# A change to a kernel

A Trainium2 kernel in raw Bass. Each change is traced through the code before it is run; then its result is given, and at the end why.

## The inputs

From the reference program:

~~~python
D_MODEL = 1024
BATCH = 1
SEQ = 2048
DEPTH = 1
DEC_BATCH = 8
DEC_SEQ = 1
PAST_LEN = 2048
PAGE_SIZE = 128
N_MIXERS = 4
W_GROUP = D_MODEL // N_MIXERS
D_MIX = N_MIXERS * W_GROUP
SC_WIDTH = 3
SSD_HEADS = 4
SSD_HEAD_DIM = W_GROUP // SSD_HEADS
SSD_GROUPS = 2
SSD_STATE = 128
SSD_CONV = 4
SSD_CHUNK = 128
SSD_CONV_DIM = W_GROUP + 2 * SSD_GROUPS * SSD_STATE
CF_WIDTH = 31
NSA_HEADS = 4
NSA_HEAD_DIM = W_GROUP // NSA_HEADS
CMP_STRIDE = 16
CMP_BLOCK = 2 * CMP_STRIDE
CMP_HIDDEN = 128
SEL_BLOCK = 64
SEL_TOPN = 16
SEL_LOCAL = 2
WINDOW = 512
Q_BLOCK = 128
KV_SLOTS = 4
NEG = -1e30
EPS = 1e-6
SPLITS = (W_GROUP, W_GROUP, W_GROUP, W_GROUP,
          W_GROUP, SSD_CONV_DIM, SSD_HEADS,
          2 * W_GROUP, W_GROUP,
          W_GROUP, 6 * NSA_HEAD_DIM, W_GROUP, 3 * NSA_HEADS)
D_IN = sum(SPLITS)
kernel_name = 'hymba_sconv_ssd_conformer_nsa_step'
~~~

The reference program's inputs, by name, type and shape:

~~~text
x_prompt: float32 [1, 2048, 1024]
x_sample: float32 [8, 1, 1024]
cache_kv: float32 [1, 160, 128, 4, 64]
cache_win: float32 [1, 8, 512, 2, 64]
state_sconv: float32 [1, 8, 2, 256]
state_ssm_conv: float32 [1, 8, 3, 768]
state_ssm: float32 [1, 8, 4, 64, 128]
state_cconv: float32 [1, 8, 30, 256]
page_table: int32 [8, 16]
c_prompt: float32 [1, 1024]
c_sample: float32 [8, 1024]
norm_g: float32 [1, 1024]
w_ada: float32 [1, 1024, 3072]
b_ada: float32 [1, 3072]
w_in: float32 [1, 1024, 3728]
w_out: float32 [1, 1024, 1024]
sc_w: float32 [1, 3, 256]
ssd_conv_w: float32 [1, 4, 768]
ssd_conv_b: float32 [1, 768]
ssd_dt_bias: float32 [1, 4]
ssd_A_log: float32 [1, 4]
ssd_D: float32 [1, 4]
ssd_norm_g: float32 [1, 256]
cf_w: float32 [1, 31, 256]
cf_b: float32 [1, 256]
cf_ln_g: float32 [1, 256]
cf_ln_b: float32 [1, 256]
q_g: float32 [1, 64]
k_g: float32 [1, 3, 64]
cmp_pe: float32 [1, 2, 32, 64]
cmp_w1: float32 [1, 2, 32, 64, 128]
cmp_b1: float32 [1, 2, 128]
cmp_w2: float32 [1, 2, 128, 64]
cmp_b2: float32 [1, 2, 64]
~~~

## The kernel

This version passes the check below. Parts that the changes do not touch are left out, as marked.

~~~python
from contextlib import ExitStack
import concourse.bass as bass
from concourse import mybir
F32 = mybir.dt.float32
I32 = mybir.dt.int32
ALU = mybir.AluOpType
ACT = mybir.ActivationFunctionType
AX = mybir.AxisListType
P = 128
D = 1024
KT = D // P
W = 256
T = 2048
NC = T // P
NS = 8
# ... lines 16 to 21 left out
H, HD = 4, 64
PAST = 2048
PAGES = PAST // P
NCMP = T // 16 - 1
NBLK = T // 64
# ... lines 27 to 29 left out
SCALE = HD ** -0.5
# ... lines 31 to 48 left out
        self.io = io
def chain(eng, sem):
    count = [0]
    def link(ins):
        count[0] += 1
        ins.then_inc(sem, 1)
        eng.wait_ge(sem, count[0])
# ... lines 56 to 61 left out
        def sb(name, shape, dt=F32):
            return ctx.enter_context(nc.sbuf_tensor(name, shape, dt))
# ... lines 64 to 228 left out
        last = m.matmul(out, k.ones[:, :], src[j], start=(j == 0), stop=(j == 1))
# ... lines 230 to 281 left out
        late = near[p + NU] if p < LATE_SLOTS else []
        busy.append(sum(load.get(s[0], 0) for s in near[p] + late) + (0 if UNITS[p].startswith("tm") else 1.3)
                    + (0.8 if UNITS[p][0:2] in ("gu", "ac", "ab") else 0))
# ... lines 285 to 291 left out
        first, done = done, min(len(taps), done + room[p])
# ... lines 293 to 329 left out
        at = 4 * u + 2 * pair + half
# ... lines 331 to 334 left out
def stage_trunk(nc, k, sem):
# ... lines 336 to 357 left out
        elif step[0] in ("fill", "qA"):
            bank3.append(step)
        elif step[0] in ("cA", "cB", "bA"):
# ... lines 361 to 366 left out
    with ExitStack() as ctx:
        def sb(name, shape, dt=F32):
            return ctx.enter_context(nc.sbuf_tensor(name, shape, dt))
        hl = k.h_lo
        with nc.sbuf_tensor("h_hi", [P, KT, GT], FR) as hh:
# ... lines 372 to 385 left out
        ao, first = h32[:, 0, :], h32[:, 1, :]
# ... lines 387 to 420 left out
        late_in = [sem(f"late_pages{b}") for b in range(NPB)]
# ... lines 422 to 1164 left out
def stage_gather(nc, k, sem):
    NQ = 1 + NS
    NB = NPB
    PAIRS = T // 2
    PADC = KCF - 1
    M = NCMP
# ... lines 1171 to 1180 left out
    after = EARLY_TURNS
# ... lines 1182 to 1198 left out
    with ExitStack() as ctx:
        def sb(name, shape, dt=F32):
            return ctx.enter_context(nc.sbuf_tensor(name, shape, dt))
# ... lines 1202 to 1215 left out
        st = sb("kc_st", [P, 3, NQ])
        rows = sb("m_rows", [NS, NSROW])
# ... lines 1218 to 1224 left out
        prod = sb("m_prod", [P, NS, PADC])
# ... lines 1226 to 1245 left out
        late_in = [sem(f"late_pages{b}") for b in range(NB)]
# ... lines 1247 to 1256 left out
        def _(sp):
            for i in range(2):
                first = stage_rows[i].start
# ... lines 1260 to 1317 left out
        def _(pe):
            m = nc.tensor
            def turn(t):
                kind, q, b4 = turns[t]
# ... lines 1322 to 1347 left out
            def bias(n):
# ... lines 1349 to 1354 left out
            def first_layer(gi, n):
                qs = groups[gi]
# ... lines 1357 to 1465 left out
        def raw_copy(copy, t):
            kind, q, b4 = turns[t]
# ... lines 1468 to 1470 left out
            for i in range(2):
                for half in range(2):
                    src = bank[i * HD:(i + 1) * HD, :].rearrange(order_in, t=2, j=8)[:, half]
# ... lines 1474 to 1483 left out
        def _(act):
# ... lines 1485 to 1506 left out
            def mix(slot):
# ... lines 1508 to 1546 left out
                elif slot == 16:
                    act.wait_ge(z["out"], 1)
                    for j in range(2):
                        b = PB + j * PB_ROWS
                        last = a.activation(accs[:, j, :], accs[:, j, :], ACT.Silu, bias=k.par[:, b + B_LNB:b + B_LNB + 1],
                                            scale=k.par[:, b + B_LNG:b + B_LNG + 1])
# ... lines 1553 to 1581 left out
        def _(dve):
# ... lines 1583 to 1596 left out
            def stage():
                dve.wait_ge(z["blk_in"], 64)
                for i, kk in enumerate(k.keys):
                    for n, size in ((0, NBLK), (NBLK, 2)):
                        r = slice(HD + n, HD + n + size)
                        src = slice(stage_rows[i].start + n, stage_rows[i].start + n + size)
# ... lines 1603 to 1611 left out
            def spread_b(n):
                j, half = divmod(n, 2)
# ... lines 1614 to 1623 left out
            def x_conv():
                x0 = tile("x0")
                for q in range(4):
                    for j in range(6):
                        at = PA + j * PA_ROWS + (3, 0, 1, 2)[q]
# ... lines 1629 to 1683 left out
            def grow(n):
                j, half = divmod(n, 2)
# ... lines 1686 to 1690 left out
            def read(n):
                j, half = divmod(n, 2)
# ... lines 1693 to 1821 left out
FREE = 8
def stage_choice(nc, k, sem):
    M = NCMP
    with ExitStack() as ctx:
        def sb(name, shape, dt=F32):
            return ctx.enter_context(nc.sbuf_tensor(name, shape, dt))
        qf, cs, pcT = sb("qf", [HD, 3, H, P]), sb("cs", [P, 3, H, P]), sb("pcT", [P, 2, H, P])
        mx = sb("mx", [P, 3, 16])
        NP = NC - FREE
        imp, m8 = sb("imp", [P, NP, NBLK]), sb("m8", [P, NP, 16])
# ... lines 1832 to 1834 left out
        q_in = [sem(f"choice_q{n}") for n in range(3)]
# ... lines 1836 to 1843 left out
        def _(pe):
            m = nc.tensor
            def scores(b):
                pe.wait_ge(q_in[b % 3], 16 * (b // 3 + 1))
                if b >= 2:
                    pe.wait_ge(z["masked"], b - 1)
                for h in range(H):
                    last = m.matmul(k.ps[:, 2 + b % 2, h * P:h * P + M], qf[:, b % 3, h, :], k.kcT[:, 0, 0:M], start=True, stop=True)
                last.then_inc(z["sc_done"], 1)
# ... lines 1853 to 1875 left out
        def _(act):
            def exps(b):
                act.wait_ge(z["masked"], b + 1)
                for h in range(H):
                    last = nc.scalar.activation(cs[:, b % 3, h, 0:M], cs[:, b % 3, h, 0:M], ACT.Exp, scale=SCALE,
                                                bias=mx[:, b % 3, h:h + 1], accum_out=mx[:, b % 3, 8 + h:9 + h])
                last.then_inc(z["exp_done"], 1)
            def probs(b):
# ... lines 1884 to 1886 left out
                nc.scalar.copy(pcT[0:M, b % 2].rearrange("p h q -> p (h q)"), k.ps[0:M, 4 + b % 2, :]).then_inc(z["p_cp"], 1)
            def share(b):
# ... lines 1889 to 1899 left out
        def _(dve):
# ... lines 1901 to 1907 left out
            def mask(b):
# ... lines 1909 to 1917 left out
                v.tensor_scalar(mx[:, b % 3, 0:4], mx[:, b % 3, 0:4], -1e20, -SCALE, ALU.max, ALU.mult).then_inc(z["masked"], 1)
            def normalise(b):
# ... lines 1920 to 1925 left out
                if b >= FREE:
                    dve.wait_ge(z["probs"], b + 1)
                    v.tensor_reduce(k.pg[:, b - FREE, 1:1 + M], c.rearrange("p h c -> p c h"), AX.X, ALU.add).then_inc(z["seen"], 1)
# ... lines 1929 to 1932 left out
            def at(o):
# ... lines 1934 to 1961 left out
def stage_attention(nc, k, sem):
# ... lines 1963 to 1973 left out
    for qb in range(NC):
        mine = tiles_of(qb)
        units = units_of(qb + 1) if qb + 1 < NC else []
        first, last, ready = (1, len(mine) - 4, len(mine) - 2) if len(mine) >= 6 else (0, len(mine) - 1, len(mine) - 1)
        done = 0
        for n, (kind, t) in enumerate(mine):
# ... lines 1980 to 1989 left out
            if units:
                if n == 0:
                    order.append(("q", qb + 1))
                upto = 0 if n < first else min(len(units), len(units) * (n - first + 1) // (last - first + 1))
# ... lines 1994 to 1998 left out
    with ExitStack() as ctx:
        def sb(name, shape, dt=F32):
            return ctx.enter_context(nc.sbuf_tensor(name, shape, dt))
# ... lines 2002 to 2014 left out
        q_in = [sem("a_q0"), sem("a_q1")]
# ... lines 2016 to 2022 left out
        def _(sp):
            for qb in range(NC):
                if qb >= 2:
                    sp.wait_ge(z["q_done"], qb - 1)
                for half in range(2):
                    sp.dma_start(q_raw[half * HD:(half + 1) * HD, qb % 2, :].rearrange("d (h t) -> d h t", h=H),
                                 k.q_dram[:, :, qb * P:(qb + 1) * P].rearrange("j (e d) t -> d (j e) t", d=HD)).then_inc(q_in[qb % 2], 16)
                if qb % 4 == 3:
                    n = EARLY[qb // 4]
                    landed = sem(f"early_pages{n}")
# ... lines 2033 to 2035 left out
        def _(pe):
# ... lines 2037 to 2039 left out
            def scores(i):
                qb, kind, t, first, _ = tiles[i]
                if i >= NST:
                    pe.wait_ge(z["exp_done"], i - NST + 1)
                if first and kind == "sel":
                    pe.wait_ge(z["misc_rd"], misc_at["shift", qb])
                masked, both = k.keys[0 if kind == "sel" else 1]
                R = HD + NBLK + 2
                c, bank = slice(t * P, (t + 1) * P), k.ps[:, i % NST, :]
                low = kind == "win" and t == qb - 4
                m.matmul(bank, masked[0:R, c], qhi[0:R, qb % 2, :], start=True, stop=False)
                last = m.matmul(bank, both[:, c], qboth[:, qb % 2, :], start=False, stop=not (low or t == qb))
                if low or t == qb:
                    last = m.matmul(bank, id_b[:, :], (lowT_b if low else upper_b)[:, :], start=False, stop=True)
                last.then_inc(z["st_done"], 1)
            def values(i):
                if i < 0:
                    return
                qb, kind, t, first, end = tiles[i]
# ... lines 2059 to 2062 left out
                m.matmul(k.ps[0:VW, 5 + b, :], k.va[:, t, b, :], pT[:, i % NPT].rearrange("p h q -> p (h q)"),
                         start=first, stop=end).then_inc(z["pv_done"], 1)
# ... lines 2065 to 2102 left out
            for what, n in order:
                if what == "tile":
                    scores(n)
# ... lines 2106 to 2113 left out
        def _(act):
            act.wait_ge(z["ready"], 4)
            for what, n in order:
                if what == "tile":
# ... lines 2118 to 2120 left out
                    nc.scalar.activation(pT[:, n % NPT].rearrange("p h q -> p (h q)"), k.ps[:, n % NST, :], ACT.Exp,
                                         scale=SCALE).then_inc(z["exp_done"], 1)
                elif what in ("evac_sel", "evac_win"):
# ... lines 2124 to 2127 left out
                    nc.scalar.copy(oT[:, b, :], k.ps[0:VW, 5 + b, :]).then_inc(z[what], 1)
                elif what == "q":
                    if n >= 2:
                        act.wait_ge(z["st_done"], last_tile[n - 2] + 1)
                    nc.scalar.copy(qhi[HD:HD + NBLK, n % 2, :].rearrange("b (h q) -> b h q", h=H),
                                   k.biasT[HD:HD + NBLK, n * P:(n + 1) * P].rearrange("p (o q) -> p o q", o=1).broadcast_to([NBLK, H, P])
                                   ).then_inc(z["bias_in"], 1)
        @block.vector
        def _(dve):
# ... lines 2137 to 2144 left out
            def misc(step, qb):
                bank = k.ps[:, MISC, :]
                if step == "shift":
                    ns, nw = (qb + 4) // 4, (qb - max(0, qb - 4) + 4) // 4
                    for b, n in ((0, ns), (1, nw)):
                        last = v.tensor_reduce(shift[:, :, b], part_max[:, b, :, 0:n], AX.X, ALU.max)
# ... lines 2151 to 2153 left out
                if step == "shift":
                    r = slice(HD + NBLK, HD + NBLK + 2)
                    ins = v.tensor_copy(qhi[r, qb % 2, :], bank[0:2, :])
                elif step in ("part_sel", "part_win"):
# ... lines 2158 to 2160 left out
                    link(v.reciprocal(wgt[:, b, :], o[:, :, HD]))
# ... lines 2162 to 2164 left out
                else:
                    y = [k.dg[:, j, qb * P:(qb + 1) * P] for j in range(2)]
# ... lines 2167 to 2176 left out
            def queries(qb):
                dve.wait_ge(q_in[qb % 2], 32 * (qb // 2 + 1))
# ... lines 2179 to 2183 left out
                v.tensor_tensor(qboth[low, qb % 2, :], q_raw[low, qb % 2, :], qhi[low, qb % 2, :].bitcast(F32),
                                ALU.subtract).then_inc(z["q_done"], 1)
            for what, n in order:
# ... lines 2187 to 2190 left out
                elif what[0] == "max":
                    _, kind, h, a, b, col = what
                    i = count["mu"]
                    count["mu"] += 1
                    dve.wait_ge(z["mu_done"], i + 1)
                    c = part_max[:, 0 if kind == "sel" else 1, h, col:col + 1]
                    v.tensor_reduce(c, k.ps[:, 3 + i % 2, 0:(b - a) * P], AX.X, ALU.max).then_inc(z["mu_read"], 1)
                    if kind == "sel" and h == H - 1 and b == n + 1:
                        dve.wait_ge(z["mu_read"], i + 1)
# ... lines 2200 to 2205 stand in the diff
    eng.dma_start(sample_page(k, n, g), k.io["cache_kv"][0, bass.DynSlice(i, 1), :, 2:4, :].rearrange("o p s d -> (o p) (s d)")).then_inc(landed, 16)
def choose_blocks(link, v, score, spare, out, m8, chosen):
    link(v.max(m8[:, 0:8], score))
    link(v.match_replace(spare, m8[:, 0:8], score, -3e38))
    link(v.max(m8[:, 8:16], spare))
    link(v.match_replace(out, m8[:, 8:16], spare, -3e38))
    v.tensor_scalar(score, out, -2e38, NEG, ALU.is_gt, ALU.mult).then_inc(chosen, 1)
def stage_sample_attention(nc, k, sem):
    M, Q = NCMP, NS * H
    GW = 4
# ... lines 2216 to 2228 stand in the diff
        snew = sb("snew", [P, 2, Q])
        scT, pc, pcT = sb("scT", [P, Q]), sb("pc_s", [Q, P]), sb("pcT_s", [P, Q])
# ... lines 2231 to 2280 stand in the diff
            for i in range(NWO):
                load_w_out(k, sp, i, sem(f"w_out_in{i}"))
            for t in range(2):
# ... lines 2284 to 2293 stand in the diff
            link = chain(pool, z["pick"])
            link(g.memset(pick8[:, :], 1.0))
            link(g.affine_select(out=pick8[:, :], in_=pick8[:, :], pattern=[[-4, NS]], compare_op=ALU.is_ge, fill=0.0, base=0, channel_multiplier=1))
            link(g.affine_select(out=pick8[:, :], in_=pick8[:, :], pattern=[[4, NS]], compare_op=ALU.is_ge, fill=0.0, base=3, channel_multiplier=-1))
            fetch(pool, 1)
        @block.tensor
# ... lines 2300 to 2428 stand in the diff
            def at(o):
                return pg[:, 1 + o:1 + o + 4 * (NBLK - 1) + 1:4]
            b = sc[:, 0, 0:NBLK]
            link(v.scalar_tensor_tensor(out=b, in0=at(-1), scalar=0.5, in1=at(0), op0=ALU.mult, op1=ALU.add))
            link(v.tensor_tensor(b, b, at(1), ALU.add))
            link(v.tensor_tensor(b, b, at(2), ALU.add))
            link(v.scalar_tensor_tensor(out=b, in0=at(3), scalar=0.5, in1=b, op0=ALU.mult, op1=ALU.add))
# ... lines 2436 to 2492 stand in the diff
                last = v.tensor_copy(o_ch[r, h // 2, :], o3[:, :, h])
            last.then_inc(z["och"], 1)
            dve.wait_ge(z["och"], 1)
            for j in range(2):
                y = k.ys[:, 6 + j, :]
                v.tensor_tensor(y, y, o_ch[:, j, :], ALU.mult)
NWO = 4
ROW = {0: 2, 1: 3, 2: 0, 3: 1, 4: 4, 5: 5, 6: 6, 7: 7}
def load_w_out(k, eng, i, landed):
    eng.dma_start(k.x_in[:, i % NWO, :], k.io["w_out"][0, ROW[i] * P:(ROW[i] + 1) * P, :]).then_inc(landed, 16)
def y_tiles(k, t):
    return k.w_raw[:, 0:2 * 6 * P].rearrange("p (b j c) -> p b j c", b=2, j=6)[:, t % 2]
def load_y(k, eng, t, landed):
    eng.dma_start(y_tiles(k, t), k.y_dram[0:6, :, t * P:(t + 1) * P].rearrange("j p t -> p j t")).then_inc(landed, 16)
def stage_output(nc, k, sem):
    FR = mybir.dt.float32r
    NR = 3
    with ExitStack() as ctx:
        def sb(name, shape, dt=FR):
            return ctx.enter_context(nc.sbuf_tensor(name, shape, dt))
# ... lines 2513 to 2519 left out
        names = "w_hi_done w_split y_hi_done y_split mm gated added".split()
# ... lines 2521 to 2526 left out
        rows = [P] * NC + [NS]
        y_in = [sem(f"o_y{i}") for i in range(2)]
        def split(t):
            if t == NC:
                return ((k.ys[:, :, :], 0, KT),)
            return ((y_tiles(k, t), 0, 6), (k.dg[:, :, t * P:(t + 1) * P], 6, KT))
# ... lines 2533 to 2538 left out
        def _(sp):
            def load_x(t):
                src = k.io["x_prompt"][0, t * P:(t + 1) * P, :] if t < NC else k.io["x_sample"][:, 0, :]
                sp.dma_start(x_in[0:rows[t], t % NR, :], src).then_inc(x_r[t % NR], 16)
# ... lines 2543 to 2549 left out
            for t in range(NC + 1):
                sp.wait_ge(z["added"], t + 1)
                dst = k.io["y_prompt"][0, t * P:(t + 1) * P, :] if t < NC else k.io["y_sample"][:, 0, :]
                sp.dma_start(dst, y_out[0:rows[t], t % NR, :]).then_inc(out_r[t % NR], 16)
# ... lines 2554 to 2558 left out
        def _(act):
            def hi_y(t):
                if t >= 2:
                    act.wait_ge(z["mm"], t - 1)
                r = rows[t]
# ... lines 2564 to 2567 left out
                for src, a, b in split(t):
                    last = nc.scalar.copy(y_hi[:, t % 2, a:b, 0:r], src)
                last.then_inc(z["y_hi_done"], 1)
            hi_y(0)
            for i in range(KT):
                act.wait_ge(w_in[i % NWO], 16 * (i // NWO + 1))
                nc.scalar.copy(w_hi[:, i, :], w_raw[:, i % NWO, :]).then_inc(z["w_hi_done"], 1)
# ... lines 2575 to 2577 left out
        def _(pe):
            m = nc.tensor
            for t in range(NC + 1):
                r = rows[t]
# ... lines 2582 to 2584 left out
                for half in range(2):
                    bank, c = k.ps[0:r, 2 * (t % 2) + half, :], slice(half * 512, (half + 1) * 512)
# ... lines 2587 to 2595 left out
        def _(dve):
            v = nc.vector
            def lo_y(t):
                dve.wait_ge(z["y_hi_done"], t + 1)
                r = rows[t]
# ... lines 2601 to 2605 left out
            for i in range(KT):
                dve.wait_ge(z["w_hi_done"], i + 1)
                v.tensor_tensor(w_lo[:, i, :], w_raw[:, i % NWO, :], w_hi[:, i, :].bitcast(F32), ALU.subtract).then_inc(z["w_split"], 1)
            for t in range(NC + 1):
# ... lines 2610 to 2623 left out
                v.tensor_tensor(out, out, x_in[0:r, t % NR, :], ALU.add).then_inc(z["added"], 1)
# ... lines 2625 to 2632 left out
def build(nc, k):
    with ExitStack() as ctx:
        def sb(name, shape, dt=F32):
            return ctx.enter_context(nc.sbuf_tensor(name, shape, dt))
# ... lines 2637 to 2639 left out
        def run(stage):
            own = []
            def sem(name):
                if name in stores:
                    return stores[name]
                own.append(nc.alloc_semaphore(name))
                return own[-1]
            stage(nc, k, sem)
            nc.clear_and_free_semaphores(own)
            nc.all_engine_barrier()
        BF = mybir.dt.bfloat16
        k.ps = ctx.enter_context(nc.psum_tensor("ps", [P, 8, GT], F32))
        k.scores_ps = k.ps[:, 0:4, :].rearrange("p b n -> p (b n)")
        k.ones, k.ident, k.upper, k.below, k.blk64 = (sb(name, [P, P]) for name in ("ones", "ident", "upper", "below", "blk64"))
        k.id_b, k.negu_b = sb("id_b", [P, P], BF), sb("negu_b", [P, SH * P], BF)
        k.par = sb("par", [P, PEND])
        k.shift, k.scale = sb("shift", [P, KT, NS + 1]), sb("scale", [P, KT, NS + 1])
# ... lines 2657 to 2661 left out
        k.extra_dram = dram("extra_rows", (2, NBLK + 2, T))
# ... lines 2663 to 2668 left out
        with nc.sbuf_tensor("h_lo", [P, KT, GT], FR) as k.h_lo:
            pass
        k.raw0 = sb("raw0", [P, 2, 2, T // 2])
        with nc.sbuf_tensor("s_rows", [NS, 2, GT], F32) as k.srow, \
                nc.sbuf_tensor("wt_hi", [P, KT, NTM], FR) as k.wt_hi, nc.sbuf_tensor("wt_lo", [P, KT, NTM], FR) as k.wt_lo:
# ... lines 2674 to 2679 left out
        k.qs = sb("q_sample", [P, 2, NS])
        k.dg, k.ys = sb("attn_gate", [P, 2, T]), sb("y_sample", [P, 8, NS])
        compressed = ctx.enter_context(ExitStack())
        def right(name, shape, until=ctx):
            return until.enter_context(nc.sbuf_tensor(name, shape, F32, side="right"))
        k.tm = right("tm", [P, NC + 1, NTG])
        k.kcT, k.vc = right("kcT", [HD, 1 + NS, P], compressed), right("vc", [P, 1 + NS, HD], compressed)
        with ExitStack() as held:
            k.keys = [[held.enter_context(nc.sbuf_tensor(f"keys_{b}_{part}", [P, T], mybir.dt.float32r)) for part in ("masked", "both")]
# ... lines 2689 to 2692 left out
            k.pg = held.enter_context(nc.sbuf_tensor("seen", [P, NC - FREE, P + 4], F32))
# ... lines 2694 to 2716 left out
~~~

## The check

Each version is built for the chip and then run in the instruction-level simulator with its race detector on. The run must end, and the outputs must be finite and agree with the reference within bounds. A version can fail by a data race, a semaphore race, a deadlock, NaN or inf, wrong values, a read of memory that it has not written, or a refusal by the build. The simulator fills memory that was never written with NaN and refuses most reads of bytes that still belong to an earlier tile.

## Change 1, to the kernel above

~~~diff
--- before.py
+++ after.py
@@ -2200,6 +2200,8 @@
 EARLY, LATE = (0, 1, 4, 5), (2, 3, 6, 7)
 def sample_page(k, n, g):
     return k.early[:, EARLY.index(n), g, :] if n in EARLY else k.late[:, LATE.index(n), g, :]
+def pages(k, n):
+    return k.early[:, EARLY.index(n)] if n in EARLY else k.late[:, LATE.index(n)]
 def load_page(k, eng, n, g, landed):
     at = n * PAGES + g
     i = eng.value_load(k.table[0:1, at:at + 1], min_val=0, max_val=k.n_pool - 1)
@@ -2216,13 +2218,14 @@
     with ExitStack() as ctx:
         def sb(name, shape, dt=F32):
             return ctx.enter_context(nc.sbuf_tensor(name, shape, dt))
-        kT = sb("kT_s", [P, T])
+        kT = sb("kT_s", [P, 4, 4 * P])
         k.late = sb("late_pages", [P, len(LATE), PAGES, P])
         ND, N0 = 4, NS - 4
         spread_q, wide_q = sb("spread_q", [HD, ND, H, HD]), sb("wide_q", [P, ND, H, HD])
         prods, part = sb("prods", [P, 2, 4, H, HD]), sb("part_s", [P, ND, PAGES, H])
         win = k.tm[:, 0:11, :].rearrange("p t c -> p (t c)")[:, 0:NS * GW * P].rearrange("p (n g c) -> p n g c", n=NS, g=GW)
-        qT = sb("qT_s", [P, NS, H])
+        q2 = sb("q_pairs", [P, NS, 2, H])
+        qT = q2[0:HD, :, 0, :]
         newT = sb("newT_s", [HD, 4, NS])
         gd, gts = sb("gate_diag", [NS, NS, 12]), sb("gates_s", [HD, NS, 12])
         prod = sb("prod_s", [HD, 2, Q])
@@ -2231,50 +2234,39 @@
         pick8 = sb("pick8", [Q, NS])
         st = sb("st_s", [Q, 8])
         pg, sc, m8 = sb("pg_s", [NS, P + 4]), sb("sc_s", [NS, 3, NBLK + 1]), sb("m8_s", [NS, 16])
+        mask = sb("mask_s", [NS, 2, NS, PAGES, H])
         cmax = sb("cmax", [P, Q])
         dg = sb("dg_s", [Q, Q])
         M_b, pnew = sb("M_b", [P, Q]), sb("pnew", [P, Q])
         prob = sb("prob_s", [P, NS * PAGES * H])
-        o_sum, o_b, l_b = sb("o_sum", [HD, Q]), sb("o_b", [HD, Q]), sb("l_b", [HD, Q])
+        o_sum, o_b, l_b, o_odd = sb("o_sum", [HD, Q]), sb("o_b", [HD, Q]), sb("l_b", [HD, Q]), sb("o_odd", [HD, Q])
         o_ch = sb("o_ch", [P, 2, NS])
-        names = ("spread wide wide_cp bias_mm part added blk_in win_in pk tr0 cp0 gm gcp cs_ csc cst ex nrm pp pcc imp btr bcp oc sn snc ktr kcp skt scd rmx mt dgd mb sub exd2 "
+        names = ("spread wide wide_cp q_in q_two mask_in bias_mm part added win_in tr0 gm gcp cs_ csc cst ex nrm pp pcc imp oc sn snc ktr kcp scd rmx mt dgd mb sub exd2 "
                  "av comb link osum och pick").split()
         z = {n: sem("d_" + n) for n in names}
         early_in = {n: sem(f"early_pages{n}") for n in EARLY}
         late_in = {n: (sem(f"d_kin{n}"), sem(f"d_kin{n}p")) for n in LATE}
         block = ctx.enter_context(nc.Block())
-        S_ps, W_ps = k.ps[:, 0, :], k.ps[:, 1, :]
-        branches = (("sel", PAGES, 0), ("win", GW, 1))
-        batches = [("sel", n, b4) for n in range(N0) for b4 in range(4)] + [("win", n, 0) for n in range(NS)]
-        def at_of(c):
-            return (c % 4) * 512
+        S_ps, W_ps, B_ps = k.ps[:, 0, :], k.ps[:, 1, :], k.ps[:, 2, :]
+        batches = ([("sel", n, b8) for n in (0, 1) for b8 in range(2)] + [("win", n, 0) for n in range(0, NS, 2)]
+                   + [("sel", n, b8) for n in (2, 3) for b8 in range(2)])
+        WIN_DONE = 4 + NS // 2
+        NE = len(batches)
+        def pages_of(e):
+            kind, n, b8 = batches[e]
+            if kind == "sel":
+                return [(n, 8 * b8 + 2 * j) for j in range(4)]
+            return [(n + j // 2, 2 * (j % 2)) for j in range(4)]
         def wait_pages(eng, n):
             if n in EARLY:
                 eng.wait_ge(early_in[n], 16 * PAGES)
             else:
-                for landed, share in zip(late_in[n], shares):
-                    eng.wait_ge(landed, 16 * len(share))
-        def scalar_part(act):
-            for half in range(2):
-                act.wait_ge(z["wide"], half + 1)
-                nc.scalar.copy(wide_q[:, 2 * half:2 * half + 2].rearrange("p n h d -> p (n h d)"), k.ps[:, 2, :]).then_inc(z["wide_cp"], 1)
-            act.wait_ge(z["ex"], 1)
-            nc.scalar.activation(pc[:, 0:M], k.ps[0:Q, 6, 0:M], ACT.Exp, scale=SCALE, bias=st[:, 1:2], accum_out=st[:, 2:3]).then_inc(z["ex"], 1)
-            act.wait_ge(z["blk_in"], 16)
-            for c, (kind, n, b4) in enumerate(batches):
-                act.wait_ge(z["ktr"], c + 1)
-                if c >= 4:
-                    act.wait_ge(z["scd"], c - 3)
-                nc.scalar.copy(kT[0:HD, at_of(c):at_of(c) + 512], k.ps[0:HD, 3 + c % 2, :]).then_inc(z["kcp"], 1)
-            for b, (kind, G, i) in enumerate(branches):
-                act.wait_ge(z["sub"], b + 1)
-                n = NS * G * H
-                nc.scalar.activation(prob[:, 0:n], prob[:, 0:n], ACT.Exp, scale=SCALE)
-                nc.scalar.activation(pnew[:, :], pnew[:, :], ACT.Exp, scale=SCALE).then_inc(z["exd2"], 1)
-        shares = ([g for g in range(PAGES) if g % 3 < 2], [g for g in range(PAGES) if g % 3 == 2])
+                for landed in late_in[n]:
+                    eng.wait_ge(landed, 16 * PAGES // 2)
         def fetch(eng, parity):
-            for n, g in ((n, g) for n in LATE[0::2] + LATE[1::2] for g in shares[parity]):
-                load_page(k, eng, n, g, late_in[n][parity])
+            for n in LATE[0::2] + LATE[1::2]:
+                for g in range(parity, PAGES, 2):
+                    load_page(k, eng, n, g, late_in[n][parity])
         @block.sync
         def _(sp):
             fetch(sp, 0)
@@ -2284,10 +2276,34 @@
                 load_y(k, sp, t, sem(f"first_y{t}"))
         @block.scalar
         def _(act):
-            act.dma_start(kT[HD:HD + NBLK, :], k.extra_dram[0, 0:NBLK, :]).then_inc(z["blk_in"], 16)
-            for n in range(NS):
+            def load_win(n):
                 act.dma_start(win[:, n], k.io["cache_win"][0, n].rearrange("(g p) s d -> p g (s d)", p=P)).then_inc(z["win_in"], 16)
-            scalar_part(act)
+            def keys_out(e):
+                act.wait_ge(z["ktr"], e + 1)
+                if e >= 4:
+                    act.wait_ge(z["scd"], e - 3)
+                nc.scalar.copy(kT[:, e % 4, :], k.ps[:, 3 + e % 2, :]).then_inc(z["kcp"], 1)
+            for half in range(2):
+                load_win(half)
+                act.wait_ge(z["wide"], half + 1)
+                nc.scalar.copy(wide_q[:, 2 * half:2 * half + 2].rearrange("p n h d -> p (n h d)"), B_ps).then_inc(z["wide_cp"], 1)
+            keys_out(0)
+            keys_out(1)
+            load_win(2)
+            act.wait_ge(z["ex"], 1)
+            nc.scalar.activation(pc[:, 0:M], k.ps[0:Q, 6, 0:M], ACT.Exp, scale=SCALE, bias=st[:, 1:2], accum_out=st[:, 2:3]).then_inc(z["ex"], 1)
+            for e in range(2, NE):
+                keys_out(e)
+                if e < 7:
+                    load_win(e + 1)
+                if e == NE - 2:
+                    act.wait_ge(z["sub"], 1)
+                    n = NS * GW * H
+                    nc.scalar.activation(prob[:, 0:n], prob[:, 0:n], ACT.Exp, scale=SCALE)
+                    nc.scalar.activation(pnew[:, :], pnew[:, :], ACT.Exp, scale=SCALE).then_inc(z["exd2"], 1)
+            act.wait_ge(z["sub"], 2)
+            nc.scalar.activation(prob[:, :], prob[:, :], ACT.Exp, scale=SCALE)
+            nc.scalar.activation(pnew[:, :], pnew[:, :], ACT.Exp, scale=SCALE).then_inc(z["exd2"], 1)
         @block.gpsimd
         def _(pool):
             g = nc.gpsimd
@@ -2300,129 +2316,179 @@
         def _(pe):
             m = nc.tensor
             one = k.ones
+            def keys(e):
+                kind = batches[e][0]
+                if kind == "sel":
+                    wait_pages(pe, batches[e][1])
+                else:
+                    pe.wait_ge(z["win_in"], 16 * NS)
+                if e >= 2:
+                    pe.wait_ge(z["kcp"], e - 1)
+                for j, (n, g) in enumerate(pages_of(e)):
+                    src = (pages(k, n) if kind == "sel" else win[:, n])[:, g:g + 2, 0:HD]
+                    for odd in range(2):
+                        last = m.matmul(k.ps[odd * HD:(odd + 1) * HD, 3 + e % 2, j * P:(j + 1) * P], src[:, odd, :], k.ident[:, :],
+                                        start=True, stop=True)
+                last.then_inc(z["ktr"], 1)
+            def scores(e):
+                pe.wait_ge(z["kcp"], e + 1)
+                if e == 0:
+                    pe.wait_ge(z["q_two"], 1)
+                kind = batches[e][0]
+                bank, per = (S_ps, PAGES) if kind == "sel" else (W_ps, GW)
+                for j, (n, g) in enumerate(pages_of(e)):
+                    at = (n * per + g) * H
+                    last = m.matmul(bank[:, at:at + 2 * H], kT[:, e % 4, j * P:(j + 1) * P],
+                                    q2[:, n, :, :].rearrange("p a h -> p (a h)"), start=True, stop=True)
+                last.then_inc(z["scd"], 1)
+            def pool_max(i):
+                pe.wait_ge(z["rmx"], i + 1)
+                m.transpose(k.ps[0:Q, 5, 0:P], cmax[:, :], k.ident[:, :]).then_inc(z["mt"], 1)
+            def spread_max(i):
+                pe.wait_ge(z["dgd"], i + 1)
+                m.matmul(k.ps[:, 6, 0:Q], one[0:Q, :], dg[:, :], start=True, stop=True).then_inc(z["mb"], 1)
+            def pool_values(i, G, v):
+                if i == 1:
+                    for n in range(N0, NS):
+                        wait_pages(pe, n)
+                pe.wait_ge(z["exd2"], i + 1)
+                p4 = prob[:, 0:NS * G * H].rearrange("p (n g h) -> p n g h", n=NS, h=H)
+                for g in range(G):
+                    m.matmul(k.ps[0:HD, 5, 0:Q], one[:, 0:HD], p4[:, :, g, :], start=(g == 0), stop=(g == G - 1))
+                for n in range(0, NS, 2):
+                    for g in range(G):
+                        for odd in range(2):
+                            out = k.ps[odd * HD:(odd + 1) * HD, 7, (n + odd) * H:(n + odd + 1) * H]
+                            last = m.matmul(out, v(n + odd, g), p4[:, n + odd, g, :], start=(g == 0), stop=(g == G - 1))
+                last.then_inc(z["av"], 1)
             for i, c in enumerate((128, 192, 256, 320)):
                 last = m.transpose(k.ps[0:HD, 6, (H + i) * NS:(H + i + 1) * NS], k.tm[0:NS, NC, c:c + HD], k.ident[0:NS, 0:NS])
             last.then_inc(z["tr0"], 1)
             pe.wait_ge(z["gm"], 1)
             m.matmul(k.ps[0:HD, 7, 0:96], one[0:NS, 0:HD], gd[:, :, :].rearrange("a n g -> a (n g)"), start=True, stop=True).then_inc(z["tr0"], 1)
+            pe.wait_ge(z["q_in"], 1)
+            for n in range(NS):
+                last = m.matmul(k.ps[0:M, 5, n * H:(n + 1) * H], k.kcT[0:HD, 1 + n, 0:M], qT[:, n, :], start=True, stop=True)
+            last.then_inc(z["cs_"], 1)
             for half in range(2):
                 pe.wait_ge(z["spread"], 1)
                 if half:
                     pe.wait_ge(z["wide_cp"], 1)
-                m.matmul(k.ps[:, 2, :], one[0:HD, :], spread_q[:, 2 * half:2 * half + 2].rearrange("k n h d -> k (n h d)"),
+                m.matmul(B_ps, one[0:HD, :], spread_q[:, 2 * half:2 * half + 2].rearrange("k n h d -> k (n h d)"),
                          start=True, stop=True).then_inc(z["wide"], 1)
-            pe.wait_ge(z["cp0"], 2)
-            for n in range(NS):
-                last = m.matmul(k.ps[0:M, 5, n * H:(n + 1) * H], k.kcT[0:HD, 1 + n, 0:M], qT[0:HD, n, :], start=True, stop=True)
-            last.then_inc(z["cs_"], 1)
+                keys(half)
+            pe.wait_ge(z["csc"], 1)
             pe.wait_ge(z["sn"], 1)
+            m.transpose(k.ps[0:Q, 6, 0:M], scT[0:M, :], k.ident[0:M, 0:M]).then_inc(z["cst"], 1)
             pe.wait_ge(z["gcp"], 1)
             m.matmul(k.ps[:, 7, 0:2 * Q], one[0:HD, :], prod[:, :, :].rearrange("d b q -> d (b q)"), start=True, stop=True).then_inc(z["snc"], 1)
-            pe.wait_ge(z["csc"], 1)
-            m.transpose(k.ps[0:Q, 6, 0:M], scT[0:M, :], k.ident[0:M, 0:M]).then_inc(z["cst"], 1)
+            scores(0)
+            keys(2)
+            scores(1)
             pe.wait_ge(z["nrm"], 1)
             pe.wait_ge(z["pick"], 3)
             m.matmul(k.ps[0:NS, 5, 0:M], pick8[:, :], pc[:, 0:M], start=True, stop=True)
             m.transpose(k.ps[0:M, 6, 0:Q], pc[:, 0:M], k.ident[0:Q, 0:Q]).then_inc(z["pp"], 1)
+            keys(3)
+            scores(2)
             pe.wait_ge(z["pcc"], 1)
             for n in range(NS):
                 last = m.matmul(k.ps[0:HD, 6, n * H:(n + 1) * H], k.vc[0:M, 1 + n, :], pcT[0:M, n * H:(n + 1) * H], start=True, stop=True)
             last.then_inc(z["oc"], 1)
-            pe.wait_ge(z["imp"], 1)
-            m.transpose(k.ps[0:NBLK, 5, 0:NS], sc[:, 0, 0:NBLK], k.ident[0:NS, 0:NS]).then_inc(z["btr"], 1)
-            pe.wait_ge(z["bcp"], 1)
-            pe.wait_ge(z["osum"], 1)
-            def pool_max(b):
-                pe.wait_ge(z["rmx"], b + 1)
-                m.transpose(k.ps[0:Q, 5, 0:P], cmax[:, :], k.ident[:, :]).then_inc(z["mt"], 1)
-                pe.wait_ge(z["dgd"], b + 1)
-                m.matmul(k.ps[:, 6, 0:Q], one[0:Q, :], dg[:, :], start=True, stop=True).then_inc(z["mb"], 1)
-            def pool_values(b, G, v):
-                if b == 0:
-                    for n in range(N0, NS):
-                        wait_pages(pe, n)
-                pe.wait_ge(z["exd2"], b + 1)
-                p4 = prob[:, 0:NS * G * H].rearrange("p (n g h) -> p n g h", n=NS, h=H)
-                for g in range(G):
-                    m.matmul(k.ps[0:HD, 5, 0:Q], one[:, 0:HD], p4[:, :, g, :], start=(g == 0), stop=(g == G - 1))
-                for n in range(NS):
-                    for g in range(G):
-                        last = m.matmul(k.ps[0:HD, 7, n * H:(n + 1) * H], v(n, g), p4[:, n, g, :], start=(g == 0), stop=(g == G - 1))
-                last.then_inc(z["av"], 1)
-            NE = len(batches)
-            def keys(e):
-                kind, n, b4 = batches[e]
-                if kind == "sel":
-                    wait_pages(pe, n)
-                    src = [sample_page(k, n, 4 * b4 + t)[:, 0:HD] for t in range(4)]
-                else:
-                    pe.wait_ge(z["win_in"], 16 * NS)
-                    src = [win[:, n, t, 0:HD] for t in range(4)]
-                if e >= 2:
-                    pe.wait_ge(z["kcp"], e - 1)
-                for t in range(4):
-                    last = m.transpose(k.ps[0:HD, 3 + e % 2, t * P:(t + 1) * P], src[t], k.ident[:, :])
-                last.then_inc(z["ktr"], 1)
-            def scores(e):
-                pe.wait_ge(z["kcp"], e + 1)
-                kind, n, b4 = batches[e]
-                sel = kind == "sel"
-                rows = HD + NBLK if sel else HD
-                at = 4 * (4 * n + b4) if sel else 4 * n
-                for t in range(4):
-                    last = m.matmul((S_ps if sel else W_ps)[:, (at + t) * H:(at + t + 1) * H],
-                                    kT[0:rows, at_of(e) + t * P:at_of(e) + (t + 1) * P], qT[0:rows, n, :], start=True, stop=True)
-                last.then_inc(z["scd"], 1)
-            pe.wait_ge(z["blk_in"], 16)
+            for e in range(4, NE):
+                keys(e)
+                scores(e - 1)
+                if e == WIN_DONE + 1:
+                    pe.wait_ge(z["osum"], 1)
+                    pool_max(0)
+                elif e == WIN_DONE + 2:
+                    spread_max(0)
+            scores(NE - 1)
             pe.wait_ge(z["wide_cp"], 2)
-            B4 = k.ps[:, 2, 0:ND * PAGES * H].rearrange("p (n g h) -> p n g h", n=ND, h=H)
-            for g in range(PAGES):
-                last = m.matmul(B4[:, :, g, :], kT[HD:HD + NBLK, g * P:(g + 1) * P], qT[HD:HD + NBLK, N0:NS, :], start=True, stop=True)
+            pe.wait_ge(z["mask_in"], 1)
+            for j in range(2):
+                last = m.matmul(B_ps[j * HD:(j + 1) * HD, :], one[0:NS, 0:HD], mask[:, j].rearrange("a n g h -> a (n g h)"), start=True, stop=True)
             last.then_inc(z["bias_mm"], 1)
-            keys(0)
-            for e in range(NE):
-                if e + 1 < NE:
-                    keys(e + 1)
-                scores(e)
-            pool_max(0)
-            pool_values(0, PAGES, lambda n, g: sample_page(k, n, g)[:, HD:P])
+            pool_values(0, GW, lambda n, g: win[:, n, g, HD:P])
             pe.wait_ge(z["comb"], 1)
             pool_max(1)
-            pool_values(1, GW, lambda n, g: win[:, n, g, HD:P])
+            spread_max(1)
+            pool_values(1, PAGES, lambda n, g: sample_page(k, n, g)[:, HD:P])
         @block.vector
         def _(dve):
             v = nc.vector
             link = chain(dve, z["link"])
-            link(v.memset(pg[:, :], 0.0))
             gate = k.tm[0:NS, NC, 384:396].rearrange("n (o g) -> n o g", o=1).broadcast_to([NS, NS, 12])
             v.tensor_tensor(gd[:, :, :], gate, k.ident[0:NS, 0:NS].rearrange("n (m o) -> n m o", o=1).broadcast_to([NS, NS, 12]), ALU.mult).then_inc(z["gm"], 1)
-            dve.wait_ge(z["tr0"], 1)
             for h in range(H):
-                last = v.tensor_copy(qT[0:HD, :, h], k.qs[(h % 2) * HD:(h % 2 + 1) * HD, h // 2, :])
-            last.then_inc(z["cp0"], 1)
-            dve.wait_ge(z["cp0"], 1)
+                last = v.tensor_copy(q2[0:HD, :, 0, h], k.qs[(h % 2) * HD:(h % 2 + 1) * HD, h // 2, :])
+            last.then_inc(z["q_in"], 1)
+            dve.wait_ge(z["q_in"], 1)
             for n in range(ND):
                 last = v.tensor_tensor(spread_q[:, n], k.ident[0:HD, 0:HD].rearrange("k (o d) -> k o d", o=1).broadcast_to([HD, H, HD]),
-                                       qT[0:HD, N0 + n, :].rearrange("k (h o) -> k h o", o=1).broadcast_to([HD, H, HD]), ALU.mult)
+                                       qT[:, N0 + n, :].rearrange("k (h o) -> k h o", o=1).broadcast_to([HD, H, HD]), ALU.mult)
             last.then_inc(z["spread"], 1)
-            v.tensor_copy(newT[:, :, :].rearrange("d i n -> d (i n)"), k.ps[0:HD, 6, Q:2 * Q]).then_inc(z["cp0"], 1)
-            dve.wait_ge(z["cp0"], 2)
+            v.memset(q2[0:HD, :, 1, :], 0.0)
+            v.memset(q2[HD:P, :, 0, :], 0.0)
+            v.tensor_copy(q2[HD:P, :, 1, :], qT).then_inc(z["q_two"], 1)
+            dve.wait_ge(z["cs_"], 1)
+            v.tensor_copy(scT[0:M, :], k.ps[0:M, 5, 0:Q]).then_inc(z["csc"], 1)
+            dve.wait_ge(z["tr0"], 2)
+            link(v.tensor_copy(newT[:, :, :].rearrange("d i n -> d (i n)"), k.ps[0:HD, 6, Q:2 * Q]))
             for b in range(2):
                 kn = newT[:, 2 * b, :].rearrange("d (n o) -> d n o", o=1).broadcast_to([HD, NS, H])
-                last = v.tensor_tensor(prod[:, b, :].rearrange("d (n h) -> d n h", h=H), qT[0:HD, :, :], kn, ALU.mult)
+                last = v.tensor_tensor(prod[:, b, :].rearrange("d (n h) -> d n h", h=H), qT, kn, ALU.mult)
             last.then_inc(z["sn"], 1)
-            dve.wait_ge(z["tr0"], 2)
             v.tensor_copy(gts[:, :, :].rearrange("d n g -> d (n g)"), k.ps[0:HD, 7, 0:96]).then_inc(z["gcp"], 1)
-            dve.wait_ge(z["cs_"], 1)
-            v.tensor_copy(scT[0:M, :], k.ps[0:M, 5, 0:Q]).then_inc(z["csc"], 1)
-            dve.wait_ge(z["snc"], 1)
-            v.tensor_copy(snew[:, :, :].rearrange("p b q -> p (b q)"), k.ps[:, 7, 0:2 * Q])
+            link(v.memset(pg[:, :], 0.0))
+            def dots(first, upto):
+                for c in range(first, upto):
+                    i, b4 = divmod(c, 4)
+                    n = N0 + i
+                    if b4 == 0:
+                        wait_pages(dve, n)
+                        dve.wait_ge(z["wide_cp"], i // 2 + 1)
+                    at, tile = pages(k, n)[:, 4 * b4:4 * b4 + 4, 0:HD], prods[:, b4 % 2]
+                    link(v.tensor_tensor(tile, at.rearrange("p g (o d) -> p g o d", o=1).broadcast_to([P, 4, H, HD]),
+                                         wide_q[:, i].rearrange("p (o h) d -> p o h d", o=1).broadcast_to([P, 4, H, HD]), ALU.mult))
+                    link(v.tensor_reduce(part[:, i, 4 * b4:4 * b4 + 4, :], tile, AX.X, ALU.add))
+            def first_max(i, s4):
+                v.tensor_reduce(cmax[:, :].rearrange("p (n h) -> p n h", h=H), s4.rearrange("p n g h -> p n h g"), AX.X, ALU.max).then_inc(z["rmx"], 1)
+            def row_max(i):
+                dve.wait_ge(z["mt"], i + 1)
+                link(v.tensor_reduce(st[:, 4:5], k.ps[0:Q, 5, 0:P], AX.X, ALU.max))
+                v.tensor_scalar(dg[:, :], k.ident[0:Q, 0:Q], st[:, 4:5], None, ALU.mult).then_inc(z["dgd"], 1)
+            def subtract(i, b, G, s4):
+                dve.wait_ge(z["mb"], i + 1)
+                link(v.tensor_tensor(M_b[:, :], k.ps[:, 6, 0:Q], snew[:, b, :], ALU.max))
+                mb = M_b[:, :].rearrange("p (n o h) -> p n o h", h=H, o=1).broadcast_to([P, NS, G, H])
+                v.tensor_tensor(prob[:, 0:NS * G * H].rearrange("p (n g h) -> p n g h", n=NS, h=H), s4, mb, ALU.subtract)
+                v.tensor_tensor(pnew[:, :], snew[:, b, :], M_b[:, :], ALU.subtract).then_inc(z["sub"], 1)
+            def combine(i, b):
+                vn = newT[:, 2 * b + 1, :].rearrange("d (n o) -> d n o", o=1).broadcast_to([HD, NS, H])
+                ob3 = o_b[:, :].rearrange("d (n h) -> d n h", h=H)
+                dve.wait_ge(z["av"], i + 1)
+                link(v.tensor_tensor(ob3, pnew[0:HD, :].rearrange("d (n h) -> d n h", h=H), vn, ALU.mult))
+                link(v.tensor_copy(o_odd[:, :], k.ps[HD:P, 7, 0:Q]))
+                link(v.tensor_tensor(l_b[:, :], k.ps[0:HD, 5, 0:Q], pnew[0:HD, :], ALU.add))
+                for odd, src in enumerate((k.ps[0:HD, 7, 0:Q], o_odd[:, :])):
+                    at = [t.rearrange("d (n a h) -> d n a h", a=2, h=H)[:, :, odd, :] for t in (o_b[:, :], src)]
+                    link(v.tensor_tensor(at[0], at[1], at[0], ALU.add))
+                link(v.reciprocal(l_b[:, :], l_b[:, :]))
+                link(v.tensor_tensor(o_b[:, :], o_b[:, :], l_b[:, :], ALU.mult))
+                link(v.tensor_tensor(ob3, ob3, gts[:, :, 1 + b:12:3], ALU.mult))
+                v.tensor_tensor(o_sum[:, :], o_sum[:, :], o_b[:, :], ALU.add).then_inc(z["comb"], 1)
+                dve.wait_ge(z["comb"], i + 1)
             dve.wait_ge(z["cst"], 1)
             link(v.tensor_reduce(st[:, 0:1], k.ps[0:Q, 6, 0:M], AX.X, ALU.max))
             v.tensor_scalar(st[:, 1:2], st[:, 0:1], -SCALE, None, ALU.mult).then_inc(z["ex"], 1)
+            dve.wait_ge(z["snc"], 1)
+            v.tensor_copy(snew[:, :, :].rearrange("p b q -> p (b q)"), k.ps[:, 7, 0:2 * Q])
+            dots(0, 1)
             dve.wait_ge(z["ex"], 2)
             link(v.reciprocal(st[:, 3:4], st[:, 2:3]))
             v.tensor_scalar(pc[:, 0:M], pc[:, 0:M], st[:, 3:4], None, ALU.mult).then_inc(z["nrm"], 1)
+            dots(1, 2)
             dve.wait_ge(z["pp"], 1)
             v.tensor_copy(pcT[0:M, :], k.ps[0:M, 6, 0:Q]).then_inc(z["pcc"], 1)
             link(v.tensor_copy(pg[:, 1:1 + M], k.ps[0:NS, 5, 0:M]))
@@ -2436,57 +2502,38 @@
             link(v.memset(sc[:, 0, 0:1], BIG))
             link(v.memset(sc[:, 0, NBLK - 1:NBLK + 1], BIG))
             choose_blocks(link, v, sc[:, 0, :], sc[:, 1, :], sc[:, 2, :], m8, z["imp"])
-            dve.wait_ge(z["btr"], 1)
-            v.tensor_copy(qT[HD:HD + NBLK, :, :], k.ps[0:NBLK, 5, 0:NS].rearrange("b (n o) -> b n o", o=1).broadcast_to([NBLK, NS, H])).then_inc(z["bcp"], 1)
+            dve.wait_ge(z["imp"], 1)
+            own = k.ident[0:NS, 0:NS].rearrange("n (m o r) -> n m o r", o=1, r=1).broadcast_to([NS, NS, PAGES, H])
+            for j in range(2):
+                block_mask = sc[:, 0, j:NBLK:2].rearrange("n (o g r) -> n o g r", o=1, r=1).broadcast_to([NS, NS, PAGES, H])
+                last = v.tensor_tensor(mask[:, j], own, block_mask, ALU.mult)
+            last.then_inc(z["mask_in"], 1)
             dve.wait_ge(z["oc"], 1)
             v.tensor_tensor(o_sum[:, :].rearrange("d (n h) -> d n h", h=H), k.ps[0:HD, 6, 0:Q].rearrange("d (n h) -> d n h", h=H),
                             gts[:, :, 0:12:3], ALU.mult).then_inc(z["osum"], 1)
-            dve.wait_ge(z["wide_cp"], 2)
-            for i in range(ND):
-                n = N0 + i
-                wait_pages(dve, n)
-                for b4 in range(4):
-                    tile, c = prods[:, b4 % 2], 4 * i + b4
-                    at = k.early[:, EARLY.index(n), 4 * b4:4 * b4 + 4, 0:HD] if n in EARLY else k.late[:, LATE.index(n), 4 * b4:4 * b4 + 4, 0:HD]
-                    link(v.tensor_tensor(tile, at.rearrange("p g (o d) -> p g o d", o=1).broadcast_to([P, 4, H, HD]),
-                                         wide_q[:, i].rearrange("p (o h) d -> p o h d", o=1).broadcast_to([P, 4, H, HD]), ALU.mult))
-                    link(v.tensor_reduce(part[:, i, 4 * b4:4 * b4 + 4, :], tile, AX.X, ALU.add))
+            w4 = W_ps[:, 0:NS * GW * H].rearrange("p (n g h) -> p n g h", n=NS, h=H)
+            s4 = prob[:, :].rearrange("p (n g h) -> p n g h", n=NS, h=H)
+            dots(2, 8)
+            dve.wait_ge(z["scd"], WIN_DONE)
+            first_max(0, w4)
+            dots(8, 9)
+            row_max(0)
+            dots(9, 11)
+            subtract(0, 1, GW, w4)
+            dots(11, 16)
+            combine(0, 1)
             dve.wait_ge(z["bias_mm"], 1)
-            dve.wait_ge(z["scd"], len(batches))
-            n = PAGES * H
-            v.tensor_tensor(S_ps[:, N0 * n:NS * n], k.ps[:, 2, 0:ND * n], part[:, :, :, :].rearrange("p n g h -> p (n g h)"), ALU.add).then_inc(z["added"], 1)
+            dve.wait_ge(z["scd"], NE)
+            c = N0 * PAGES * H
+            v.tensor_copy(prob[:, 0:c], B_ps[:, 0:c]).then_inc(z["added"], 1)
             dve.wait_ge(z["added"], 1)
-            def softmax(b, G):
-                n = NS * G * H
-                s4 = (W_ps if b else S_ps)[:, 0:n].rearrange("p (n g h) -> p n g h", n=NS, h=H)
-                dve.wait_ge(z["scd"], len(batches))
-                v.tensor_reduce(cmax[:, :].rearrange("p (n h) -> p n h", h=H), s4.rearrange("p n g h -> p n h g"), AX.X, ALU.max).then_inc(z["rmx"], 1)
-                dve.wait_ge(z["mt"], b + 1)
-                link(v.tensor_reduce(st[:, 4:5], k.ps[0:Q, 5, 0:P], AX.X, ALU.max))
-                v.tensor_scalar(dg[:, :], k.ident[0:Q, 0:Q], st[:, 4:5], None, ALU.mult).then_inc(z["dgd"], 1)
-                dve.wait_ge(z["mb"], b + 1)
-                link(v.tensor_tensor(M_b[:, :], k.ps[:, 6, 0:Q], snew[:, b, :], ALU.max))
-                mb = M_b[:, :].rearrange("p (n h) -> p n h", h=H)
-                p4 = prob[:, 0:n].rearrange("p (n g h) -> p n g h", n=NS, h=H)
-                for g in range(G):
-                    v.tensor_tensor(p4[:, :, g, :], s4[:, :, g, :], mb, ALU.subtract)
-                v.tensor_tensor(pnew[:, :], snew[:, b, :], M_b[:, :], ALU.subtract).then_inc(z["sub"], 1)
-            def combine(b):
-                dve.wait_ge(z["av"], b + 1)
-                vn = newT[:, 2 * b + 1, :].rearrange("d (n o) -> d n o", o=1).broadcast_to([HD, NS, H])
-                ob3 = o_b[:, :].rearrange("d (n h) -> d n h", h=H)
-                link(v.tensor_tensor(ob3, pnew[0:HD, :].rearrange("d (n h) -> d n h", h=H), vn, ALU.mult))
-                link(v.tensor_tensor(o_b[:, :], k.ps[0:HD, 7, 0:Q], o_b[:, :], ALU.add))
-                link(v.tensor_tensor(l_b[:, :], k.ps[0:HD, 5, 0:Q], pnew[0:HD, :], ALU.add))
-                link(v.reciprocal(l_b[:, :], l_b[:, :]))
-                link(v.tensor_tensor(o_b[:, :], o_b[:, :], l_b[:, :], ALU.mult))
-                link(v.tensor_tensor(ob3, ob3, gts[:, :, 1 + b:12:3], ALU.mult))
-                v.tensor_tensor(o_sum[:, :], o_sum[:, :], o_b[:, :], ALU.add).then_inc(z["comb"], 1)
-                dve.wait_ge(z["comb"], b + 1)
-            softmax(0, PAGES)
-            combine(0)
-            softmax(1, GW)
-            combine(1)
+            v.tensor_tensor(prob[:, 0:c], S_ps[:, 0:c], prob[:, 0:c], ALU.add)
+            v.tensor_tensor(prob[:, c:2 * c], B_ps[:, c:2 * c], part[:, :, :, :].rearrange("p n g h -> p (n g h)"), ALU.add).then_inc(z["added"], 1)
+            dve.wait_ge(z["added"], 2)
+            first_max(1, s4)
+            row_max(1)
+            subtract(1, 0, PAGES, s4)
+            combine(1, 0)
             o3 = o_sum[:, :].rearrange("d (n h) -> d n h", h=H)
             for h in range(H):
                 r = slice((h % 2) * HD, (h % 2 + 1) * HD)
~~~

### Trace

1. The diff, hunk by hunk.
   - `pages(k, n)` is added and returns a [P, 16, P] view of the early or late pages.
   - Allocations: `kT` becomes [P, 4, 512], and `qT` becomes a view of `q2` [P, 8, 2, 4]. `mask` and `o_odd` are new. Semaphores `q_in q_two mask_in` come in and `blk_in pk cp0 btr bcp skt` go.
   - `batches` is reordered, with `WIN_DONE`, `NE` and `pages_of`. The late fetch is split by parity.
   - ACT queue: the eight `load_win` calls are now interleaved with `keys_out(e)`, and the win softmax comes before the sel softmax.
   - PE queue: keys are transposed in page pairs by matmul into banks 3 and 4, scores go to banks 0 and 1, the mask goes to bank 2, and values go to bank 7 in two partition halves.
   - DVE queue: `dots` is spread out, and `first_max`, `row_max`, `subtract` and `combine` are split. The mask build is new.

2. Allocation. `kT` stays 2048 words per partition. `mask` adds 2*8*16*4 = 1024 words, which is 4096 bytes; `q2` adds 128 bytes and `o_odd` 128. The total cannot be formed from the printed lines. The new operands are ordinary: PE writes PSUM at start partition 0 or 64 with 64 columns, and `v.tensor_copy(o_odd[:, :], k.ps[HD:P, 7, 0:Q])` has one PSUM input. No refusal shows.

3. Who writes `q2` before `scores(0)` reads all 128 rows? Rows 0:64, a=0 are written by the four copies that end in `q_in`. Then come `memset(q2[0:HD, :, 1, :])`, `memset(q2[HD:P, :, 0, :])` and the copy into `q2[HD:P, :, 1, :]` with `q_two`. All four quadrants are written, and PE has `pe.wait_ge(z["q_two"], 1)` at e == 0. The VectorE queue is strict FIFO by the Trainium skill's PSUM page, so the last copy follows the memsets. Closed.

4. Does the pairing give the right score columns? `keys` puts page g+odd at rows 64*odd of bank 3+e%2, columns j*128. `scores` multiplies by [q 0; 0 q], so columns at..at+3 hold page g and at+4..at+7 page g+1, with `at = (n * per + g) * H`. For e=0 that is n=0, g=0,2,4,6; for a win batch n=0 it is (0,0),(0,2),(1,0),(1,2). The indices agree.

5. Early bank traffic. Bank 6 columns 32:64 are read into `newT` after `tr0` 2, and that copy is linked before `sn`. PE writes bank 6 again only after `sn`. Bank 7 is read into `gts` before `gcp`, and PE waits `gcp` before rewriting it. Bank 5 is read into `scT` before `csc`, and PE's next write there follows `nrm`. Nothing open here.

6. The kT ring and key banks. `keys(e)` for e>=2 waits `kcp` e-1, so the copy of e-2 has left bank 3+e%2. `keys_out(e)` for e>=4 waits `scd` e-3, so scores(e-4) has read slot e%4. For e=4 that is scd 1; for e=11 it is scd 8, after scores(7). These counts are sound as a ring.

7. The window loads. `batches` is four sel entries (n=0,1 times b8=0,1), e=0..3; then `range(0, NS, 2)` gives four win entries, e=4..7; then four sel entries, e=8..11. NE = 12 and `WIN_DONE` = 8. In `keys(e)` a win entry executes `pe.wait_ge(z["win_in"], 16 * NS)`, which is 128. Each `load_win(n)` adds 16, so all eight loads must have landed before `keys(4)` runs.

8. Are all eight issued by then? On the ACT queue: half=0 issues load_win(0), half=1 issues load_win(1), then keys_out(0), keys_out(1), load_win(2) and the exp. Trip e=2: keys_out(2), then load_win(3). Trip e=3: keys_out(3), then load_win(4). Trip e=4: `keys_out(4)` comes first, and its first line is `act.wait_ge(z["ktr"], e + 1)`, which is ktr 5. At that point five loads are issued, and `win_in` can reach 80.

9. Who brings ktr to 5? Only `keys(e)` increments `ktr`, once per batch, so the fifth increment is the last matmul of `keys(4)`. PE calls `keys(4)` at the top of `for e in range(4, NE)`, before `scores(3)`. It stands at `win_in` 128.

10. Can another line supply the missing 48? Old code issued all eight window loads at the head of the scalar queue; that loop is removed. In the printed stage, `load_win` is the only writer of `z["win_in"]`, and the later calls are load_win(5) after keys_out(4), load_win(6) after keys_out(5) and load_win(7) after keys_out(6). All three stand behind ACT's wait for ktr 5 in the same instruction stream. The cycle is: PE waits for loads 5..7, ACT issues them only after ktr 5, and ktr 5 is PE's next instruction after that wait.

11. Does the run reach this point? PE passes `nrm`, since ACT's exp precedes keys_out(2), and then `keys(3)` with kcp 2 and `scores(2)` with kcp 3. After `pcc` from DVE it performs the `oc` matmuls. Every one of these waits is fed by work before ACT's e=4 trip, and batches 0..3 need only early pages. DVE runs on to its own wait for `scd` 8, which never comes.

12. Remaining places, briefly. Rows 64*j of bank 2 take blocks 2g+j through `sc[:, 0, j:NBLK:2]`, 16 values, which matches token g*128+p. `prob` is overwritten for sel only after `combine(0, 1)` has waited `av` 1, so PE has finished reading the win probabilities. `combine` keeps even samples from rows 0:64 and odd ones from `o_odd`, matching the output split. None of these is reached before the stall.

13. Weighing. The `win_in` cycle depends on issue order alone and holds on every schedule; no earlier race, unwritten read or refusal was found. The forecast is that the sample stage stops with PE at `win_in` 128 and ACT at `ktr` 5.

Verdict before the run: it deadlocks (chance of passing: 3 in 100).

### Result

The version deadlocked.

~~~text
DeadlockException: Deadlock detected!
simulate(): machine quiescent with 6 timeline(s) still parked — deadlock:
  Core 0: PE waits for ACT, ACT waits for PE.
  Core 0: PE is stuck at I-18488 (EventSemaphore, just before kernel.py:2330): d_win_in (Sem133) is 80 and must be >= 128. ACT I-17843 (DMACopy, kernel.py:2280) would add 16, but comes 2 instructions after I-17841, where ACT is stuck; 2 more instructions would add to it.
  Core 0: ACT is stuck at I-17841 (EventSemaphore, just before kernel.py:2285): d_ktr (Sem148) is 4 and must be >= 5. PE I-18496 (Matmult, kernel.py:2330) would add 1, but comes 8 instructions after I-18488, where PE is stuck; 7 more instructions would add to it.
  Core 0: PL is stuck at I-19044 (EventSemaphore, just before kernel.py:2695): barrier_Pool_Activation_PE_DVE_SP_gather (Sem96) is 1 and must be >= 4. SP I-19054 (Drain, just before kernel.py:2590) would add 1, but comes 1 instruction after I-19042, where SP is stuck; 14 more instructions would add to it.
  Core 0: SP is stuck at I-19042 (EventSemaphore, just after kernel.py:2553): barrier_Pool_Activation_PE_DVE_SP_release (Sem97) is 0 and must be >= 1. PL I-19045 (EventSemaphore, just before kernel.py:2695) would add 4, but comes 1 instruction after I-19044, where PL is stuck; 3 more instructions would add to it.
  Core 0: DVE is stuck at I-18920 (TensorReduce, kernel.py:2456): d_scd (Sem150) is 3 and must be >= 8. PE I-18501 (Matmult, kernel.py:2341) would add 1, but comes 12 instructions after I-18488, where PE is stuck; 8 more instructions would add to it.
~~~

## Trying a fix

Step 10 found this cycle: PE I-18488 sees d_win_in at 80 of 128, while ACT I-17841 sees d_ktr at 4 of 5. The repair must issue loads 5 to 7 before `keys_out(4)`; the full 128 count then stays, because with all eight loads possibly in flight on the one semaphore a partial count identifies no load.

~~~diff
--- before.py
+++ after.py
@@ -2295,6 +2295,7 @@
             for e in range(2, NE):
                 keys_out(e)
-                if e < 7:
-                    load_win(e + 1)
+                if e < 4:
+                    for n in range(3 * e - 3, min(3 * e, NS)):
+                        load_win(n)
                 if e == NE - 2:
                     act.wait_ge(z["sub"], 1)
~~~

Trip 2 now issues loads 3, 4 and 5, and trip 3 issues 6 and 7. With loads 0 to 2 that is eight, so `win_in` reaches 128 without `ktr` 5. The later waits for `sub` 1, `mb` 1 and `kcp` 12 appear acyclic. Allocation is unchanged by the patch. What remains is risk from code that the stall kept from running: the split maximum, the mask or a buffer whose placement lies in lines left out. Chance of passing: 86 in 100.

The patched version passed the check.

The passing run confirms that all eight window loads are now issued before the copy that waits for `keys(4)`; the patched version was not run on a chip. The patch cures the fault and keeps the wait for 128. It gives up part of the interleaving: loads 5 to 7 no longer follow `keys_out(4)` to `keys_out(6)`. Issuing loads 5 to 7 at any other point ahead of `keys_out(4)` would also break the cycle. The fix's statement that the repair must issue them there is too strong: with one semaphore per load, each window batch could wait only for the two loads it reads, and the changed order could stay.

## Why change 1 failed

A wait can be met only if none of the increments it needs stands, in its own queue, behind a wait that can be released only by what the waiter does after its own wait, directly or through other queues. In the kernel before the change all eight loads were issued at the head of ACT's queue, before any `ktr` wait. A chip would hang too: the Trainium skill's page on debugging hangs names an unsatisfiable set of semaphore waits as a cause.

The trace in hindsight. The forecast was right, by the right cause; steps 7 to 10 decided it. Two details are false. Step 10 calls `ktr` 5 PE's next instruction after the `win_in` wait, but it sits on the last of the eight matmuls of `keys(4)`, and the message places it 8 instructions after the wait. Step 12 says that none of its items is reached before the stall, but DVE builds `mask` from `sc[:, 0, j:NBLK:2]` ahead of its wait for `scd` 8, where the message finds it. Neither touches the cycle. The result settles that the build accepts the version and that the run reaches `keys(4)` without an earlier reported fault. Step 2's space total rested on left-out lines, and the build's acceptance answers it. The rest of step 12 (PE's mask matmuls into bank 2, the sel `prob` and `combine`) lies after the stall in the failing version; the patched version runs those lines unchanged in the simulator and passes.

To carry over. When DMA issues move from the head of a queue to between that queue's waits, count for each consumer wait how many issues precede the first wait that needs what the consumer does after its own wait. If the consumer waits for the total of all loads, all of them have to be issued before that point.
